# A change to a kernel

A Trainium2 kernel in Tile for eight cores. Each change is traced through the code before it is run; then its result is given, and at the end why.

## The inputs

From the reference program:

~~~python
D_MODEL = 2048
BATCH = 1
SEQ = 256
DEPTH = 2
HEAD_DIM = 128
HEADS_PER_MIXER = D_MODEL // HEAD_DIM // 4
D_MIX = 4 * HEADS_PER_MIXER * HEAD_DIM
Q_BLOCK = 128
GRID_W = 64
NORM_EPS = 1e-6
ROPE_THETA = 10000.0
A_HEADS = HEADS_PER_MIXER
A_HALF = HEAD_DIM // 2
B_HEADS = HEADS_PER_MIXER
B_Q_RANK = 512
B_KV_RANK = 256
B_NOPE = 128
B_ROPE = 64
B_V = HEAD_DIM
C_HEADS = HEADS_PER_MIXER
C_KV_HEADS = C_HEADS // 2
D_HEADS = HEADS_PER_MIXER
D_PATTERNS = ((128, 1), (512, 4), (2048, 16))
D_PAD = max(w // 2 for w, _ in D_PATTERNS)
REL_BUCKETS = 32
REL_MAX_DIST = 1024
REL_HEADS = A_HEADS + D_HEADS
FFN_HIDDEN = -(-(8 * D_MODEL) // (3 * 256)) * 256
A_W = A_HEADS * HEAD_DIM
C_QW = C_HEADS * HEAD_DIM
C_KVW = C_KV_HEADS * HEAD_DIM
D_W = D_HEADS * HEAD_DIM
IN_SIZES = (A_W, A_W, A_W, B_Q_RANK, B_KV_RANK, B_ROPE, C_QW, C_KVW, C_KVW, D_W, D_W, D_W)
IN_COLS = sum(IN_SIZES)
SPLIT_POINTS = tuple(sum(IN_SIZES[:i + 1]) for i in range(len(IN_SIZES) - 1))
def setup_float32(seed: int = 0) -> dict:
    key = jax.random.key(0)
    ks = jax.random.split(key, 18)
    f32 = jnp.float32
    def nrm(k, shape, scale):
        return jax.random.normal(k, shape, f32) * scale
    def gain(k, shape):
        return 1.0 + 0.02 * jax.random.normal(k, shape, f32)
    return {
        'x': nrm(ks[0], (BATCH, SEQ, D_MODEL), 1.0),
        'rel_bias': nrm(ks[1], (REL_BUCKETS, REL_HEADS), 0.5),
        'norm_mix_pre': gain(ks[2], (DEPTH, D_MODEL)),
        'norm_mix_post': gain(ks[3], (DEPTH, D_MODEL)),
        'norm_ffn_pre': gain(ks[4], (DEPTH, D_MODEL)),
        'norm_ffn_post': gain(ks[5], (DEPTH, D_MODEL)),
        'w_in': nrm(ks[6], (DEPTH, D_MODEL, IN_COLS), D_MODEL ** -0.5),
        'diff_lambda': nrm(ks[7], (DEPTH, 4, A_HALF), 0.1),
        'diff_subln': gain(ks[8], (DEPTH, HEAD_DIM)),
        'mla_q_norm': gain(ks[9], (DEPTH, B_Q_RANK)),
        'mla_kv_norm': gain(ks[10], (DEPTH, B_KV_RANK)),
        'mla_w_uq': nrm(ks[11], (DEPTH, B_Q_RANK, B_HEADS * (B_NOPE + B_ROPE)), B_Q_RANK ** -0.5),
        'mla_w_ukv': nrm(ks[12], (DEPTH, B_KV_RANK, B_HEADS * (B_NOPE + B_V)), B_KV_RANK ** -0.5),
        'gqa_q_norm': gain(ks[13], (DEPTH, HEAD_DIM)),
        'gqa_k_norm': gain(ks[14], (DEPTH, HEAD_DIM)),
        'w_out': nrm(ks[15], (DEPTH, D_MIX, D_MODEL), D_MIX ** -0.5),
        'w_gate_up': nrm(ks[16], (DEPTH, D_MODEL, 2 * FFN_HIDDEN), D_MODEL ** -0.5),
        'w_down': nrm(ks[17], (DEPTH, FFN_HIDDEN, D_MODEL), FFN_HIDDEN ** -0.5),
    }
def setup_float32(seed=0):
    import zlib
    import numpy as np
    out = dict(_drawn_inputs(seed))
    spreads = {}
    factors = {'norm_ffn_post': 3.565,
     'diff_subln': 8.936,
     'mla_q_norm': 8.0,
     'mla_kv_norm': 8.0,
     'gqa_q_norm': 8.0,
     'gqa_k_norm': 8.0}
    for name, (base, spread) in spreads.items():
        noise = np.random.default_rng([zlib.crc32(name.encode()), seed]).standard_normal(out[name].shape)
        drawn = base * np.exp(spread * noise) if base else spread * noise
        out[name] = jnp.asarray(drawn.astype(out[name].dtype))
    for name, factor in factors.items():
        out[name] = (out[name] * factor).astype(out[name].dtype)
    return out
def setup_inputs():
    return {k: jnp.asarray(v).astype(jnp.bfloat16) for k, v in setup_float32(0).items()}
~~~

## The kernel

This version passes the check below. Parts that the changes do not touch are left out, as marked.

~~~python
import math
import numpy as np
import ml_dtypes
import concourse.bass as bass
from concourse import mybir
BF = mybir.dt.bfloat16
F32 = mybir.dt.float32
ALU = mybir.AluOpType
ACT = mybir.ActivationFunctionType
AX = mybir.AxisListType
GROUPS = [list(range(8))]
EPS = 1e-6
NK = 16
def input_shard_spec():
    return {}
def _bf(a):
    return np.ascontiguousarray(np.asarray(a, np.float32).astype(ml_dtypes.bfloat16))
def _t5_bucket(rel):
    half, max_exact = 16, 8
    ret = np.where(rel > 0, half, 0)
    n = np.abs(rel)
    nf = np.maximum(n, max_exact).astype(np.float32)
    large = max_exact + (
        np.log((nf / np.float32(max_exact)).astype(np.float32)) / np.float32(math.log(1024 / max_exact))
        * np.float32(half - max_exact)
    ).astype(np.int32)
    large = np.minimum(large, half - 1)
    return ret + np.where(n < max_exact, n, large)
CB_COLS = ("ident", "anti", "mean", "perm", "stk", "stks", "sown", "soth", "s16")
def _consts():
# ... lines 31 to 33 left out
    mean = np.full((128, 128), 1.0 / 2048, np.float32)
    perm = (p[:, None] == (p ^ 32)[None, :]).astype(np.float32)
    stk = ((p[:, None] == (p % 64)[None, :]) & (p[:, None] < 64)).astype(np.float32)
    stks = ((p[:, None] == ((p % 64) ^ 32)[None, :]) & (p[:, None] < 64)).astype(np.float32)
# ... lines 38 to 42 left out
    sel16 = ((p[:, None] % 16) == np.arange(16)[None, :]).astype(np.float32)
    cbf = _bf(np.concatenate([ident, anti, mean, perm, stk, stks, sel_own, sel_oth, sel16], 1))
    tok = np.arange(256)
    def inv(dim):
        return (10000.0 ** (-np.arange(0, dim, 2, dtype=np.float32) / dim)).astype(np.float32)
    inv64 = inv(64)
    def cs(pos):
        a = pos.astype(np.float32)[:, None] * inv64[None, :]
        return np.cos(a).astype(np.float32), np.sin(a).astype(np.float32)
# ... lines 52 to 83 left out
def interleave(*gens):
    live = [[g, d] for g, d in gens]
    while live:
        for item in list(live):
            if item[1] > 0:
                item[1] -= 1
                continue
            try:
                next(item[0])
            except StopIteration:
                live.remove(item)
def kernel(tc, ins, outs):
# ... lines 96 to 100 left out
    d_oh = nc.inline_tensor(oh_np, name="c_oh")
    d_role = nc.inline_tensor(role_np, name="c_role")
    pid = nc.partition_id()
    b = pid % 2
    hd = pid // 2
    SP = nc.sync
    V, SC, GP, PE = nc.vector, nc.scalar, nc.gpsimd, nc.tensor
    x_in, out = ins["x"], outs[0]
    win, wout, wgu, wdn = ins["w_in"], ins["w_out"], ins["w_gate_up"], ins["w_down"]
    from contextlib import ExitStack
    with ExitStack() as st:
        cp = st.enter_context(tc.sbuf_pool(name="const", bufs=1))
        wp = st.enter_context(tc.sbuf_pool(name="wts", bufs=1))
        sp_ = st.enter_context(tc.sbuf_pool(name="act", bufs=1))
        pp = st.enter_context(tc.psum_pool(name="ps", bufs=1))
        dp = st.enter_context(tc.tile_pool(name="dr", bufs=1, space=bass.MemoryType.DRAM))
        def acc(shape, dtype=F32):
            return pp.tile(shape, dtype, name="ps_acc", tag="acc", bufs=4)
        def wk(shape, dtype=F32):
            return pp.tile(shape, dtype, name="ps_wk", tag="wk", bufs=4)
        cache = {}
        def S(name, shape, dtype):
            if name not in cache:
                cache[name] = sp_.tile(shape, dtype, name=name)
            return cache[name]
        _alt = {}
        def S2(name, shape, dtype, n=2):
            i = _alt.get(name, 0)
            _alt[name] = i + 1
            return S(f"{name}_{i % n}", shape, dtype)
        SYNC = mybir.DependencyInfo(mybir.DependencyClass.Sync, mybir.DependencyReason.DATA)
        gate = [None]
        def load(out_ap, in_ap):
            d = SP.dma_start(out=out_ap, in_=in_ap)
            if gate[0] is not None:
                tc.add_manual_dep(d.ins, gate[0].ins.name, SYNC, reason="load pacing")
            return d
        SC.preload_act_table_set("natural_log_exp_and_others")
        cbf = cp.tile([128, cbf_np.shape[1]], BF, name="cbf")
        xin = S("ysend1", [128, 2048], BF)[0:32, :]
        xf = wp.tile([128, 6, 2048], BF, name="xfull", tag="wd")
        SP.dma_start(out=cbf[:], in_=d_cbf[:, :])
        for t in range(2):
            SP.dma_start(out=xf[:, t, :], in_=x_in[0, 128 * t : 128 * t + 128, :])
        C = {}
        o = 0
        for n, w in zip(CB_COLS, (128,) * 6 + (32, 32, 16)):
            C[n] = cbf[:, o : o + w]
            o += w
        ident, mean = C["ident"], C["mean"]
        vecs = cp.tile([128, 128], BF, name="vecs")
        vnames = ["norm_mix_pre", "norm_mix_post", "norm_ffn_pre", "norm_ffn_post"]
        for i, n in enumerate(vnames):
            SC.dma_start(out=vecs[32 * i : 32 * i + 32, :], in_=ins[n].rearrange("l (k p) -> (l k) p", p=128))
        vecs2 = cp.tile([18, 128], BF, name="vecs2")
        role = cp.tile([128, 8], F32, name="role")
        oh = cp.tile([34, 512], BF, name="oh")
        tabc = cp.tile([34, 1], BF, name="tabc")
        lv = S("lv", [128, 512], BF)
        GP.dma_start(out=oh[:], in_=d_oh[bass.ds(b * 34, 34), :])
        V.memset(tabc[32:34, :], 1.0)
        GP.dma_start(out=tabc[0:32, :], in_=ins["rel_bias"][:, bass.ds(b * 4 + hd, 1)])
        GP.dma_start(out=role[:], in_=d_role[bass.ds(b * 128, 128), :])
        SC.dma_start(out=vecs2[0:8, :], in_=ins["mla_q_norm"].rearrange("l (k p) -> (l k) p", p=128))
        SC.dma_start(out=vecs2[8:12, :], in_=ins["mla_kv_norm"].rearrange("l (k p) -> (l k) p", p=128))
        SC.dma_start(out=vecs2[12:14, :], in_=ins["diff_subln"][:, :])
        SC.dma_start(out=vecs2[14:16, :], in_=ins["gqa_q_norm"][:, :])
        SC.dma_start(out=vecs2[16:18, :], in_=ins["gqa_k_norm"][:, :])
        W = {}
        def iv(l):
            return win[l].rearrange("(k p) c -> p k c", p=128)
        def ld_wcb(l):
            W["cb"] = wp.tile([128, NK, 256], BF, name=f"wcb{l}", tag="wcb")
            for c0, c1 in ((128, 1536), (0, 2368)) if l == 0 else ((0, 2368), (128, 1536)):
                load(W["cb"][:, :, c0 : c0 + 128], iv(l)[:, :, bass.ds(pid * 128 + c1, 128)])
        def ld_wqkv(l, j0=0, j1=3):
            if j0 == 0:
                W["qkv"] = wp.tile([128, NK, 384], BF, name=f"wqkv{l}", tag="wqkv")
            for j in range(j0, j1):
                load(W["qkv"][:, :, 128 * j : 128 * j + 128], iv(l)[:, :, bass.ds(b * 3392 + hd * 128 + 512 * j, 128)])
        def ld_u(l):
            W["uq"] = wp.tile([128, 4, 256], BF, name=f"uq{l}", tag="uq")
            load(W["uq"][:, :, 0:192], ins["mla_w_uq"][l].rearrange("(k p) c -> p k c", p=128)[:, :, bass.ds(hd * 192, 192)])
            W["ukv"] = wp.tile([128, 2, 256], BF, name=f"ukv{l}", tag="ukv")
            load(W["ukv"][:], ins["mla_w_ukv"][l].rearrange("(k p) c -> p k c", p=128)[:, :, bass.ds(hd * 256, 256)])
        def ld_wo(l):
            W["wo"] = wp.tile([128, 3, 2048], BF, name=f"wo{l}", tag="wo")
            load(W["wo"][:, 0, :], wout[l, bass.ds(b * 1536 + hd * 128, 128), :])
            load(W["wo"][:, 1, :], wout[l, bass.ds(hd * 128 + 512, 128), :])
            load(W["wo"][:, 2, :], wout[l, bass.ds(hd * 128 + 1024, 128), :])
        def ld_wgu(l, u):
            gv = wgu[l].rearrange("(k p) c -> p k c", p=128)
            if u == 0:
                W["gu"] = [wp.tile([128, 4, 1408], BF, name=f"wgu{l}_{i}", tag=f"wgu{i}") for i in range(4)]
            w = W["gu"][u // 2][:, 2 * (u % 2) : 2 * (u % 2) + 2]
            ks = slice(2 * u, 2 * u + 2)
            load(w[:, :, 0:704], gv[:, ks, bass.ds(pid * 704, 704)])
            load(w[:, :, 768:1408], gv[:, ks, bass.ds(pid * 704 + 5632, 640)])
            load(w[:, :, 704:768], gv[:, ks, bass.ds(pid * 704 + 6272, 64)])
        def ld_wd(l):
            W["d"] = wp.tile([128, 6, 2048], BF, name=f"wd{l}", tag="wd")
            for k0, k1 in ((0, 3), (3, 5)):
                load(
                    W["d"][:, k0:k1, :],
                    wdn[l, bass.ds(pid * 704 + 128 * k0, 128 * (k1 - k0)), :].rearrange("(k p) c -> p k c", p=128),
                )
            load(W["d"][0:64, 5, :], wdn[l, bass.ds(pid * 704 + 640, 64), :])
        ld_wcb(0)
        for t in range(2):
            load(xin[16 * t : 16 * t + 16, :], x_in[0, bass.ds(pid * 16 + 128 * t, 16), :])
        class Exchange:
            def __init__(self, early=False, **dsts):
                self.early, self.pend = early, {}
                self.es = ExitStack()
                self.cc = self.es.enter_context(
                    tc.collective(replica_groups=GROUPS, shared_outs=list(dsts.values()), sems=len(dsts))
                )
                self.slot = {n: (ap, self.cc.sems[i]) for i, (n, ap) in enumerate(dsts.items())}
            def wait(self, name):
                ap, sem, inc = self.pend.pop(name)
                self.cc.wait_inc(sem, inc, acquire=[ap])
            def send(self, name, src, prod, wait=True, **kw):
                ap, sem = self.slot[name]
                inc = self.cc.remote_dma_broadcast_einops(ap, src, remote_sem=sem, **kw)
                gate[0] = prod if self.early else self.cc.last_trigger
                self.pend[name] = (ap, sem, inc)
                if wait:
                    self.wait(name)
            def close(self):
                self.es.close()
        AG = dict(repeat="R p f -> S p R f")
        A2A = dict(rearrange="R (S i) c -> S (R i) c", sizes=dict(i=16))
        xT = sp_.tile([128, NK, 32], F32, name="xT")
        hT = [sp_.tile([128, 8, NK, 16], BF, name=f"hT{t}") for t in range(2)]
        cball = sp_.tile([128, 2, 8, 384], BF, name="cball")
        bufA, bufB = (sp_.tile([128, 2048], BF, name=n) for n in ("bufA", "bufB"))
        def hview(a):
            return a[:].rearrange("p (r k i) -> p r k i", r=8, k=NK)
        bufC = sp_.tile([128, 2048], BF, name="bufC")
# ... lines 240 to 243 left out
        epst = cp.tile([128, 1], F32, name="epst")
        V.memset(epst[:], EPS)
        PIN = {}
        def rsq(dst, src, scale=1.0, bias=None):
            SC.activation(dst, src, ACT.Ln, scale=scale, bias=epst[:] if bias is None else bias)
            PIN["rsq"] = SC.activation(dst, dst, ACT.Exp, scale=-0.5)
        def half(j, t):
            return S(f"Pad_{j}", [128, 2, 256], F32)[:, t, :].rearrange("p (k i) -> p k i", k=NK)
        def kbc(r):
            return r[:, None, :].to_broadcast([128, NK, 16])
        def fl(a):
            return a.rearrange("p r k i -> p r (k i)")
        def fl2(a):
            return a.rearrange("p k i -> p (k i)")
        pt1 = wk([128, 128], BF)
        PE.transpose(pt1[:], vecs[:], ident)
        gT = cp.tile([128, 4, 2, 16], F32, name="gT")
        V.tensor_copy(gT[:].rearrange("p a l k -> p (a l k)"), pt1[:])
        RB = [S(f"rad_{t}", [128, 128], F32) for t in range(2)]
        def first_h(t):
            ms = S(f"r{t}", [128, 16], F32)[:, 0:1]
            PIN["sq"] = SC.activation(xf[:, 2, :], xf[:, t, :], ACT.Square, accum_out=ms)
            for q in range(2):
                px = (acc if t else wk)([128, 8, 128], BF)
                for j in range(8):
                    k = 8 * q + j
                    PE.transpose(px[:, j, :], xf[:, t, 128 * k : 128 * k + 128], ident)
                dst = hT[t][:, :, 8 * q : 8 * q + 8, :].rearrange("p r k i -> p k r i")
                src = px[:].rearrange("p k (r i) -> p k r i", r=8)
                V.tensor_copy(dst, src)
        wg0 = [xf[:, 3 + i, :].rearrange("p (k c) -> p k c", k=NK) for i in range(3)]
        def fold_cb():
            w = W["cb"]
            def batch(eng, i, col, k0, n):
                ks = slice(k0, k0 + n)
                g = gT[:, 0, 0, ks][:, :, None].to_broadcast([128, n, 128])
                eng.tensor_tensor(wg0[i][:, ks, :], w[:, ks, col : col + 128], g, op=ALU.mult)
# ... lines 281 to 286 left out
            for k0 in range(8, 16, 2):
                batch(GP, 0, 0, k0, 2)
            batch(V, 0, 0, 0, 4)
            batch(V, 0, 0, 4, 4)
        def gained_x(t):
            if t:
                for k in range(NK):
                    SC.activation(hTl[t][:, :, k, :], hT[t][:, :, k, :], ACT.Copy, scale=gT[:, 0, 0, k : k + 1])
                return
            for q in range(2):
                ks = slice(8 * q, 8 * q + 8)
                g = gT[:, 0, 0, ks][:, None, :, None].to_broadcast([128, 8, 8, 16])
                V.tensor_tensor(hTl[t][:, :, ks, :], hT[t][:, :, ks, :], g, op=ALU.mult)
        def row_scale(t):
            ms = S(f"r{t}", [128, 16], F32)[:, 0:1]
            rsq(ms, ms, scale=1.0 / 2048)
            V.tensor_scalar(ms, ms, 2048.0, None, op0=ALU.mult)
            dg = S(f"Wad_{t}", [128, 256], BF)
            V.tensor_scalar(dg[:, 0:128], ident, ms, None, op0=ALU.mult)
            V.scalar_tensor_tensor(dg[:, 128:256], ident, ms, dg[:, 0:128], op0=ALU.mult, op1=ALU.subtract)
            pr = wk([128, 128])
            for a in range(2):
                PE.matmul(pr[:], lhsT=mean, rhs=dg[:, 128 * a : 128 * a + 128], start=(a == 0), stop=(a == 1))
            V.tensor_copy(RB[t][:], pr[:])
        def grow(n, l):
            return gT[:, vnames.index(n), l, :][:, :, None].to_broadcast([128, NK, 16])
        def stat(sq):
            pr = wk([128, 16])
            for k in range(NK):
                PE.matmul(pr[:], lhsT=mean, rhs=sq[:, k, :], start=(k == 0), stop=(k == NK - 1))
            return pr
        SXX = [S(f"sxx{t}", [128, 16], F32) for t in range(2)]
        def send_norm(ex, xg, pr_r, lo, t):
            rb = kbc(pr_r)
            hs = S(f"hs{t}", [128, NK, 16], BF)
            ph = PIN["hs"] = V.tensor_tensor(hs[:], xg, rb, op=ALU.mult)
            if lo:
                hf = half(0, t)
                V.tensor_tensor(hf, xg, rb, op=ALU.mult)
            ex.send(f"h{t}", fl2(hs[:]), ph, wait=not lo, **AG)
            if lo:
                hl = S(f"sqb{t}", [128, NK, 16], BF)
                ph = V.tensor_tensor(hl[:], hf, hs[:], op=ALU.subtract)
                ex.send(f"l{t}", fl2(hl[:]), ph, **AG)
                ex.wait(f"h{t}")
        ex = Exchange(early=True, **cbdst)
        def own_x():
            px = wk([128, NK, 32], BF)
            for k in range(NK):
                PE.transpose(px[:, k, :], xin[:, 128 * k : 128 * k + 128], ident[0:32, 0:32])
            for t in range(2):
                xs = xT[:, :, 16 * t : 16 * t + 16]
                V.tensor_copy(xs, px[:, :, 16 * t : 16 * t + 16])
                sq = S(f"sq{t}", [128, NK, 16], BF)
                SC.activation(sq[:], xs, ACT.Square)
                V.tensor_copy(SXX[t][:], stat(sq)[:])
        cf = cp.tile([128, 1024], F32, name="cf")
        caT, cbT, cosT, sinT = (cf[:, 256 * i : 256 * i + 256] for i in range(4))
        qtab = cp.tile([128, 128], F32, name="qtab")
        ld_u(0)
        def load_tables():
            load(cf[:], d_cf[:, :])
            load(qtab[:], d_qt[bass.ds(b * 128, 128), :])
        gT2 = cp.tile([128, 18], F32, name="gT2")
        gc = cp.tile([128, 4], BF, name="gc")
        gsw = cp.tile([128, 4], F32, name="gsw")
        def setup_gains():
            pt2 = wk([128, 18], BF)
            PE.transpose(pt2[:], vecs2[:], ident[0:18, 0:18])
            V.tensor_copy(gT2[:], pt2[:])
            V.tensor_copy(gc[:], gT2[:, 14:18])
            pgs = wk([128, 4])
            PE.matmul(pgs[:], lhsT=C["perm"], rhs=gc[:], start=True, stop=True)
            V.tensor_copy(gsw[:], pgs[:])
        isA, isD = role[:, 4:5], role[:, 5:6]
        def setup_hankel():
            vhl = S("vhl", [1, 2, 512], BF)
            pv = wk([1, 512])
            PE.matmul(pv[:], lhsT=tabc[:], rhs=oh[:], start=True, stop=True)
            vhl = S("vhl", [1, 2, 512], BF)
            V.tensor_copy(vhl[:, 0, :], pv[:])
            V.tensor_tensor(vhl[:, 1, :], pv[:], vhl[:, 0, :], op=ALU.subtract)
        def load_hankel():
            vhl = S("vhl", [1, 2, 512], BF)
            va = vhl[:]
            for t in range(2):
                for a in range(2):
                    src = bass.AP(
                        tensor=va.tensor, offset=va.offset + 512 * a + 128 - 128 * t, ap=[list(va.ap[0]), [1, 128], [1, 256]]
                    )
                    load(hank[:, t, a, :], src)
            lvl = ins["diff_lambda"].rearrange("l a d -> (l a d)")[None, :].to_broadcast([128, 512])
            load(lv[:], lvl)
        subg = cp.tile([128, 2], F32, name="subg")
        neglam = cp.tile([128, 2], F32, name="neglam")
        lvs = cp.tile([128, 2, 2], F32, name="lvs")
        lve = cp.tile([128, 2, 2], F32, name="lve")
        hank = cp.tile([128, 2, 2, 256], BF, name="hank")
        hankS = cp.tile([128, 2, 2, 256], BF, name="hankS")
        def setup_ad():
            lvm = S("uf_0", [128, 256], F32)[:].rearrange("p (l a d) -> p l a d", l=2, a=2)
            lvv = lv[:].rearrange("p (l a c d) -> p l a c d", l=2, a=2, c=2)
            GP.tensor_tensor(lvm, lvv[:, :, :, 0, :], lvv[:, :, :, 1, :], op=ALU.mult)
            V.tensor_reduce(lvs[:], lvm, axis=AX.X, op=ALU.add)
            SC.activation(lve[:], lvs[:], ACT.Exp)
            for l in range(2):
                li = 0.8 - 0.6 * math.exp(-0.3 * l)
                GP.tensor_tensor(neglam[:, l : l + 1], lve[:, l, 1:2], lve[:, l, 0:1], op=ALU.subtract)
                GP.tensor_scalar(neglam[:, l : l + 1], neglam[:, l : l + 1], -li, isA, op0=ALU.add, op1=ALU.mult)
                GP.tensor_scalar(subg[:, l : l + 1], gT2[:, 12 + l : 13 + l], 1.0 - li, isA, op0=ALU.mult, op1=ALU.mult)
                GP.tensor_tensor(subg[:, l : l + 1], subg[:, l : l + 1], isD, op=ALU.add)
            yield
        tabKA = cp.tile([128, 256], F32, name="tabKA")
        tabKB = cp.tile([128, 256], F32, name="tabKB")
        tabQA = cp.tile([128, 128], F32, name="tabQA")
        tabQB = cp.tile([128, 128], F32, name="tabQB")
        uqh = wp.tile([128, 4, 256], BF, name="uqh")
        uql = wp.tile([128, 4, 256], BF, name="uql")
        ukh = wp.tile([128, 2, 256], BF, name="ukh")
        ukl = wp.tile([128, 2, 256], BF, name="ukl")
        def prep(l):
            uq, ukv = W["uq"], W["ukv"]
            def fold(src, hi, lo, c0, n):
                for k in range(n):
                    g = gT2[:, c0 + k : c0 + k + 1]
                    SC.activation(hi[:, k, :], src[:, k, :], ACT.Copy, scale=g)
                    V.scalar_tensor_tensor(lo[:, k, :], src[:, k, :], g, hi[:, k, :], op0=ALU.mult, op1=ALU.subtract)
            fold(ukv, ukh, ukl, 8 + 2 * l, 2)
            V.tensor_copy(uq[:, :, 192:224], uq[:, :, 160:192])
            V.tensor_copy(uq[:, :, 224:256], uq[:, :, 128:160])
            GP.tensor_scalar(tabKA[:], caT, gT2[:, 16 + l : 17 + l], None, op0=ALU.mult)
            GP.tensor_scalar(tabKB[:], cbT, gsw[:, 2 + l : 3 + l], None, op0=ALU.mult)
            fold(uq, uqh, uql, 4 * l, 4)
            own = bass.ds(b * 128, 128)
            V.tensor_scalar(tabQA[:], caT[:, own], gT2[:, 14 + l : 15 + l], 128.0 ** -0.5, op0=ALU.mult, op1=ALU.mult)
            V.tensor_scalar(tabQB[:], cbT[:, own], gsw[:, l : l + 1], 128.0 ** -0.5, op0=ALU.mult, op1=ALU.mult)
        q0T = S("q0T", [128, 2, 128], BF)
        q1T = S("q1T", [128, 2, 128], BF)
        kT = S("kT", [128, 2, 128], BF)
        vT = S("vT", [128, 2, 128], BF)
        vad = S("vad", [128, 2, 128], BF)
        mixS = S("mixS", [128, 2, 128], BF)
        mixB = S("mixB", [128, 128], BF)
        mixC = S("mixC", [128, 128], BF)
        knh, knl = S("knh", [128, 2, 128], BF), S("knl", [128, 2, 128], BF)
        krh, krl = S("krh", [128, 2, 128], BF), S("krl", [128, 2, 128], BF)
        vb = S("vb", [128, 2, 128], BF)
        kob = S("kob", [128, 2, 128], BF)
        cvn = S("cvn", [128, 2, 128], BF)
        def proj(dst, w, col, src, first=True, last=True):
            for k in range(NK):
                PE.matmul(
                    dst, lhsT=w[:, k, col : col + 128], rhs=src[:, :, k, :], start=first and k == 0, stop=last and k == NK - 1
                )
        def in_cb(t, ex):
            cbs = S(f"cbs{t}", [128, 384], BF)
            w = W["cb"]
            pc = acc([128, 128])
            proj(pc[:], w, 0, hT[t])
            SC.copy(cbs[:, 0:128], pc[:])
            yield
            pb = acc([128, 128])
            proj(pb[:], w, 128, hT[t], True, False)
            yield
            proj(pb[:], w, 128, hTl[t], False, True)
            PIN["a"] = SC.copy(cbs[:, 128:256], pb[:])
            PIN["v"] = V.tensor_tensor(cbs[:, 256:384], pb[:], cbs[:, 128:256], op=ALU.subtract)
# ... lines 454 to 473 left out
        def in_ad(t, rb=None):
            w = W["qkv"]
            src = hT[t] if rb is None else hTl[t]
            p = acc([128, 3, 128])
            s = bass.ds(b if t == 0 else 1 - b, 1)
            proj(p[:, 0, :], w, 0, src)
            for i, qT in enumerate((q0T, q1T)):
                if rb is None:
                    V.tensor_scalar(qT[:, s, :], p[:, 0:1, :], role[:, i : i + 1], None, op0=ALU.mult)
                else:
                    V.scalar_tensor_tensor(
                        qT[:, s, :], p[:, 0:1, :], role[:, i : i + 1], rb[:, None, :], op0=ALU.mult, op1=ALU.mult
# ... lines 486 to 488 left out
            if rb is None:
                SC.copy(kT[:, t, :], p[:, 1, :])
            else:
                V.tensor_tensor(kT[:, t, :], p[:, 1, :], rb[:], op=ALU.mult)
            yield
            proj(p[:, 2, :], w, 256, src)
            if rb is None:
                SC.copy(vT[:, t, :], p[:, 2, :])
            else:
                V.tensor_tensor(vT[:, t, :], p[:, 2, :], rb[:], op=ALU.mult)
            pt = wk([128, 128], BF)
# ... lines 500 to 502 left out
        def ptrans(src, name):
            pt = wk([128, 2, 128], BF)
            for kbk in range(2):
                PE.transpose(pt[:, kbk, :], src[:, 128 * kbk : 128 * kbk + 128], ident)
            PT = S(name, [128, 2, 128], BF)
            V.tensor_copy(PT[:], pt[:])
            return PT
        def ad_attn(l, s):
            pl = acc([128, 2, 256])
            for m, qT in enumerate((q0T, q1T)):
                PE.matmul(pl[:, m, :], lhsT=qT[:, s, :], rhs=kT[:].rearrange("p t k -> p (t k)"), start=True, stop=False)
                for a in range(2):
                    PE.matmul(pl[:, m, :], lhsT=C["anti"], rhs=hankS[:, s, a, :], start=False, stop=(a == 1))
            yield
            nmx = S2("nmx", [128, 2], F32)
            V.tensor_reduce(nmx[:], pl[:], axis=AX.X, op=ALU.max, negate=True)
            P = S2("Pad", [128, 2, 256], F32)
            Z = S2("Zad", [128, 2], F32)
# ... lines 521 to 530 left out
            PT = ptrans(Wt, "PTad")
# ... lines 532 to 538 left out
            pr = wk([128, 128])
            PE.matmul(pr[:], lhsT=mean, rhs=osq[:], start=True, stop=True)
            rad = S2("rad", [128, 128], F32)
            rsq(rad[:], pr[:], bias=role[:, 3:4])
# ... lines 543 to 545 left out
        def open_mix():
            PIN["exo"] = Exchange(rvo=bufA[:], rw0=bufC[:, 0:1024], rw1=bufC[:, 1024:2048], h0=hdst["h0"], h1=hdst["h1"])
        def send_oth():
            open_mix()
            ysend = bufB
            for c in range(4):
                cs = slice(512 * c, 512 * c + 512)
                py = wk([128, 512])
                PE.matmul(py[:], lhsT=mixS[:, 1, :], rhs=W["wo"][:, 0, cs], start=True, stop=True)
                if c % 2:
                    pr = SC.copy(ysend[:, cs], py[:])
                else:
                    V.tensor_copy(ysend[:, cs], py[:])
            PIN["exo"].send("rvo", ysend[:], pr, **A2A)
            yield
        def keys(l, t):
# ... lines 562 to 566 left out
            cv = S2("cv", [128, 1, 128], BF)
            V.tensor_copy(ck[:], cball[:, t, bass.ds(hd // 2 + 4, 1), 0:128])
            PIN["kv"] = V.tensor_copy(cv[:], cball[:, t, bass.ds(hd // 2 + 6, 1), 0:128])
            sqc = S("sqc", [128, 128], BF)
            PIN["ka"] = SC.activation(sqc[:], ck[:, 0, :], ACT.Square, scale=4.0)
# ... lines 572 to 578 left out
                for i in range(2):
                    PE.matmul(
                        pk[:, 2 + j, :],
                        lhsT=C[n][0:64, :],
                        rhs=cball[0:64, t, 6, 128 + 128 * i : 256 + 128 * i],
                        start=(i == 0),
                        stop=(i == 1),
                    )
            yield
            pr = wk([128, 4, 128])
            for k in range(2):
                PE.matmul(pr[:, 0, :], lhsT=mean, rhs=sqk[:, k, :], start=(k == 0), stop=(k == 1))
            PE.matmul(pr[:, 1, :], lhsT=mean, rhs=sqc[:], start=True, stop=True)
            for k in range(2):
                PE.matmul(pr[:, 2, 0:1], lhsT=sqk[:, k, :], rhs=mean[:, 0:1], start=(k == 0), stop=(k == 1))
            pcs = pr[:, 3, :]
            PE.matmul(pcs, lhsT=C["perm"], rhs=ck[:, 0, :], start=True, stop=True)
            pcv = wk([128, 128], BF)
            PE.transpose(pcv[:], cv[:, 0, :], ident)
            rk = S("rk", [128, 257], F32)
            rsq(rk[:], pr[:].rearrange("p a c -> p (a c)")[:, 0:257])
            ts = slice(128 * t, 128 * t + 128)
            kr = S("kr", [128, 128], F32)
            ku = S("ku", [128, 128], F32)
            V.tensor_tensor(kr[:], pk[:, 2, :], cosT[:, ts], op=ALU.mult)
            V.tensor_tensor(ku[:], pk[:, 3, :], sinT[:, ts], op=ALU.mult)
            GP.tensor_tensor(kr[:], kr[:], ku[:], op=ALU.add)
            yield
            ko = S("ko", [128, 128], F32)
            kv = S("kv", [128, 128], F32)
            GP.tensor_tensor(ko[:], ck[:, 0, :], tabKA[:, ts], op=ALU.mult)
            V.tensor_tensor(kv[:], pcs, tabKB[:, ts], op=ALU.mult)
            V.tensor_tensor(ko[:], ko[:], kv[:], op=ALU.add)
            kn = S("kn", [128, 128], F32)
            V.tensor_tensor(kn[:], pk[:, 0, :], rk[:, 0:128], op=ALU.mult)
            V.tensor_tensor(kob[:, t, :], ko[:], rk[:, 128:256], op=ALU.mult)
            SC.copy(knh[:, t, :], kn[:])
            SC.copy(krh[:, t, :], kr[:])
            SC.activation(vb[:, t, :], pk[:, 1, :], ACT.Identity, scale=rk[:, 256:257])
            SC.copy(cvn[:, t, :], pcv[:])
            yield
            V.tensor_tensor(knl[:, t, :], kn[:], knh[:, t, :], op=ALU.subtract)
            V.tensor_tensor(krl[:, t, :], kr[:], krh[:, t, :], op=ALU.subtract)
            yield
        def bc_state():
            return S("rqn", [128, 2], F32), S("qob", [128, 128], BF)
        def queries(l):
            cqo = S("cqo", [128, 4, 256], BF)
            PIN["kv2"] = V.tensor_copy(cqo[:], cball[:, bass.ds(b, 1), 0:4, 128:384].rearrange("p o r c -> p (o r) c"))
            cq = S("cq", [128, 128], BF)
            V.tensor_copy(cq[:], cball[:, bass.ds(b, 1), bass.ds(hd, 1), 0:128].rearrange("p t o c -> p (t o c)"))
            sqq = S("lv", [128, 512], BF)[:].rearrange("p (a c) -> p a c", a=4)
            SC.activation(sqq, cqo[:, :, 0:128], ACT.Square, scale=2.0)
            sqc = S("sqcq", [128, 128], BF)
            PIN["sqcq"] = SC.activation(sqc[:], cq[:], ACT.Square, scale=4.0)
            rqn, qob = bc_state()
            pq = wk([128, 4, 128])
            pcs = pq[:, 2, :]
            PE.matmul(pcs, lhsT=C["perm"], rhs=cq[:], start=True, stop=True)
            qo = S("qo", [128, 128], F32)
            qu = S("qu", [128, 128], F32)
            GP.tensor_tensor(qo[:], cq[:], tabQA[:], op=ALU.mult)
            V.tensor_tensor(qu[:], pcs, tabQB[:], op=ALU.mult)
            V.tensor_tensor(qob[:], qo[:], qu[:], op=ALU.add)
            yield
            for j in range(2):
                for i, (w, c0) in enumerate(((uqh, 0), (uqh, 128), (uql, 0))):
                    for k in range(4):
                        PE.matmul(
                            pq[:, j, :],
                            lhsT=w[:, k, 128 * j : 128 * j + 128],
                            rhs=cqo[:, k, c0 : c0 + 128],
                            start=(i + k == 0),
                            stop=(i + k == 5),
                        )
            pr = pq[:, 3, 0:2]
            for k in range(4):
                PE.matmul(pr[:, 0:1], lhsT=sqq[:, k, :], rhs=mean[:, 0:1], start=(k == 0), stop=(k == 3))
            PE.matmul(pr[:, 1:2], lhsT=sqc[:], rhs=mean[:, 0:1], start=True, stop=True)
            rsq(rqn[:], pr)
            V.tensor_scalar(rqn[:, 0:1], rqn[:, 0:1], 192.0 ** -0.5, None, op0=ALU.mult)
            yield
            qnh, qnl = S("qnh", [128, 128], BF), S("qnl", [128, 128], BF)
            qrh, qrl = S("qrh", [128, 128], BF), S("qrl", [128, 128], BF)
            SC.copy(qnh[:], pq[:, 0, :])
            qr = S("qr", [128, 128], F32)
            V.tensor_tensor(qr[:], pq[:, 1, :], qtab[:], op=ALU.mult)
            V.tensor_tensor(qnl[:], pq[:, 0, :], qnh[:], op=ALU.subtract)
            SC.copy(qrh[:], qr[:])
            V.tensor_tensor(qrl[:], qr[:], qrh[:], op=ALU.subtract)
            yield
        def f2(a):
            return a[:].rearrange("p t k -> p (t k)")
        def attend(pl, scale_ap, v, dst, nm):
            mx = S(nm + "mx", [128, 1], F32)
            V.tensor_reduce(mx[:], pl[:], axis=AX.X, op=ALU.max, negate=True)
            V.tensor_tensor(mx[:], mx[:], scale_ap, op=ALU.mult)
            P = S(nm + "P", [128, 256], F32)
            Z = S(nm + "Z", [128, 1], F32)
            SC.activation(P[:], pl[:], ACT.Exp, bias=mx[:], scale=scale_ap, accum_out=Z[:])
            yield
            V.reciprocal(Z[:], Z[:])
            Wt = S(nm + "W", [128, 256], BF)
            V.tensor_scalar(Wt[:], P[:], Z[:], None, op0=ALU.mult)
            yield
            PT = ptrans(Wt, nm + "PT")
            yield
            po = wk([128, 128])
            for kbk in range(2):
                PE.matmul(po[:], lhsT=v[:, kbk, :], rhs=PT[:, kbk, :], start=(kbk == 0), stop=(kbk == 1))
            SC.copy(dst, po[:])
            yield
        def c_attn():
            rqn, qob = bc_state()
            pl = wk([128, 256])
            PE.matmul(pl[:], lhsT=qob[:], rhs=f2(kob), start=True, stop=True)
            yield
            yield from attend(pl, rqn[:, 1:2], cvn, mixC[:], "c")
        def b_attn():
            rqn, _ = bc_state()
            qnh, qnl = S("qnh", [128, 128], BF), S("qnl", [128, 128], BF)
            qrh, qrl = S("qrh", [128, 128], BF), S("qrl", [128, 128], BF)
            pl = wk([128, 256])
            lt = [(qnh, knh), (qnh, knl), (qnl, knh), (qrh, krh), (qrh, krl), (qrl, krh)]
            for i, (q_, k_) in enumerate(lt):
                PE.matmul(pl[:], lhsT=q_[:], rhs=f2(k_), start=(i == 0), stop=(i == len(lt) - 1))
            yield
            yield from attend(pl, rqn[:, 0:1], vb, mixB[:], "b")
        def chain(*gs):
            for g in gs:
                yield from g
        def both(g0, g1, lag):
            n = 0
            live = [g0, g1]
            while live:
                for g in list(live):
                    if g is g1 and n < lag and g0 in live:
                        continue
                    try:
                        next(g)
                    except StopIteration:
                        live.remove(g)
                n += 1
                yield
        def post(get_pY, l, which, t, nxt, ex, lo):
# ... lines 724 to 758 left out
            xg = half(1, t)
            with tc.issue_after(mx.ins):
                V.tensor_tensor(xg, xs, grow(*nxt), op=ALU.mult)
            ex = ex or PIN["exf"]
# ... lines 763 to 770 left out
        def gate_up(t):
            wg = W["gu"]
            actT = S(f"actT{t}", [128, 6, 128], BF)
            def gu(dst, col):
                for k in range(NK):
                    PE.matmul(
                        dst, lhsT=wg[k // 4][:, k % 4, col : col + 128], rhs=hT[t][:, :, k, :], start=(k == 0), stop=(k == NK - 1)
                    )
            def silu(dst, pgv, puv, shape):
                sl = S("cP" if _alt.setdefault("sl", 0) % 2 else "bP", [128, 256], F32)[:].rearrange("p (a c) -> p a c", a=2)
                _alt["sl"] += 1
                slv = sl[0 : shape[0]] if len(shape) == 3 else sl[0 : shape[0], 0, :]
                if len(shape) == 3:
                    slv = sl[:, 0 : shape[1], :]
                SC.activation(slv, pgv, ACT.Exp, scale=-1.0)
                V.tensor_scalar(slv, slv, 1.0, None, op0=ALU.add)
                V.reciprocal(slv, slv)
                V.tensor_tensor(slv, pgv, slv, op=ALU.mult)
                V.tensor_tensor(dst, slv, puv, op=ALU.mult)
# ... lines 790 to 804 left out
        def down(l, t):
            actT = S(f"actT{t}", [128, 6, 128], BF)
            ysend = S(f"ysend{t}", [128, 2048], BF)
            rv = bufC if t == 0 else bufA
            dst = dict(rv0=rv[:, 0:1024], rv1=rv[:, 1024:2048])
            if l == 1:
                dst["of"] = hdst[f"h{t}"]
            elif t == 0:
                dst.update(h0=hdst["h0"], l0=hdst["l0"])
            else:
                dst.update(h1=hdst["h1"], l1=hdst["l1"], **cbdst)
            ex = PIN["exf"] = Exchange(**dst)
            py = [acc([128, 512]) for _ in range(4)]
            def mm(c, ks):
                for k in ks:
                    kp = 128 if k < 5 else 64
                    PE.matmul(
                        py[c][:],
                        lhsT=actT[0:kp, k, :],
                        rhs=W["d"][0:kp, k, 512 * c : 512 * c + 512],
                        start=(k == 0),
                        stop=(k == 5),
                    )
            mm(0, range(4))
            mm(1, range(4))
            for c in range(4):
                mm(c, range(4, 6) if c < 2 else range(6))
                cs = slice(512 * c, 512 * c + 512)
                if c % 2:
                    pr = PIN["da"] = SC.copy(ysend[:, cs], py[c][:])
                    hs = slice(512 * c - 512, 512 * c + 512)
                    ex.send(f"rv{c // 2}", ysend[:, hs], pr, **A2A)
                else:
                    PIN["dv"] = V.tensor_copy(ysend[:, cs], py[c][:])
            return rv
        def sel(rv):
            pY = wk([128, NK, 16])
            for k in range(NK):
                PIN["sel"] = PE.matmul(pY[:, k, :], lhsT=rv[:, 128 * k : 128 * k + 128], rhs=C["s16"], start=True, stop=True)
            return pY
        def run(g):
            for _ in g:
                pass
        def final(t):
            yield from post(lambda: sel(RV[t]), 1, "norm_ffn_post", t, None, None, False)
            xb = S(f"sqb{t}", [128, NK, 16], BF)[:].rearrange("p k i -> p (k i)").rearrange("p (j i q) -> p j i q", j=2, i=16)
            V.tensor_copy(xb, xT[:, :, 16 * t : 16 * t + 16].rearrange("p (q j) i -> p j i q", j=2))
            yield
            yield
            on = S(f"hs{t}", [128, NK, 16], BF)[:].rearrange("p k i -> p (k i)")
            po2 = wk([128, 256], BF)
            for j in range(2):
                PE.transpose(po2[:, 128 * j : 128 * j + 128], xb[:, j].rearrange("p i q -> p (i q)"), ident)
            po = V.tensor_copy(on, po2[:])
            yield
            ofv = hdst[f"h{t}"]
            PIN["exf"].send("of", on, po, **AG)
            PIN["exf"].close()
            dst = out[0, 128 * t : 128 * t + 128, :].rearrange("(r i) (q c) -> (i q) r c", r=8, q=8)
            SP.dma_start(out=dst, in_=ofv)
            yield
        def mix_sel(t, rvo, rvw):
            pY = wk([128, NK, 16])
            s2 = slice(16 * t, 16 * t + 16)
            for k in range(NK):
                ks = slice(128 * k, 128 * k + 128)
                PE.matmul(pY[:, k, :], lhsT=rvo[:, ks], rhs=C["soth"][:, s2], start=True, stop=False)
                PE.matmul(pY[:, k, :], lhsT=rvw[:, ks], rhs=C["sown"][:, s2], start=False, stop=True)
            return pY
        RV = [None, None]
        load_tables()
        ld_wqkv(0, 0, 1)
        first_h(0)
        first_h(1)
        with tc.issue_after(PIN["sq"].ins):
            fold_cb()
        row_scale(0)
        row_scale(1)
        in_cb0(ex)
        setup_hankel()
        ex.close()
        with tc.issue_after(PIN["v"].ins), tc.issue_after(PIN["a"].ins), tc.issue_after(PIN["p"].ins):
            setup_gains()
            gained_x(0)
            gained_x(1)
            A0, A1 = in_ad(0, RB[0]), in_ad(1, RB[1])
            next(A0)
            next(A1)
            prep(0)
            own_x()
        ld_wqkv(0, 1, 3)
        load_hankel()
        with tc.issue_after(PIN["v"].ins), tc.issue_after(PIN["a"].ins), tc.issue_after(PIN["p"].ins):
            run(setup_ad())
            for sl in range(2):
                GP.tensor_copy(hankS[:, sl : sl + 1], hank[:, bass.ds(b if sl == 0 else 1 - b, 1)])
        ld_wo(0)
        for u in range(6):
            ld_wgu(0, u)
        for l in range(2):
            rvo = bufA
            rvw = bufC
            att = both(c_attn(), b_attn(), 0)
            ads = both(chain(ad_attn(l, 1), send_oth()), ad_attn(l, 0), 1)
            if l == 0:
                bc = chain(keys(l, 0), both(keys(l, 1), queries(l), 0), att)
                for _ in range(5):
                    next(bc)
                with tc.issue_after(PIN["kv2"].ins), tc.issue_after(PIN["sqcq"].ins):
                    interleave((bc, 0), (chain(both(A0, A1, 0), ads), 2))
                order = [(mixC[:], 2), (mixB[:], 1), (mixS[:, 0, :], 0)]
            else:
                bc = both(keys(l, 1), queries(l), 0)
                next(bc)
                with tc.issue_after(PIN["kv"].ins), tc.issue_after(PIN["ka"].ins):
                    interleave((chain(bc, att), 0), (chain(AD1, ads), 0))
                order = [(mixC[:], 2), (mixB[:], 1), (mixS[:, 0, :], 0)]
            ysw = S("ysend0", [128, 2048], BF)
            pys = [acc([128, 512]) for _ in range(4)]
            for i, (lh, j) in enumerate(order):
                for c in range(4):
                    PE.matmul(
                        pys[c][:], lhsT=lh, rhs=W["wo"][:, j, 512 * c : 512 * c + 512], start=(i == 0), stop=(i == 2)
                    )
            for c in range(4):
                cs = slice(512 * c, 512 * c + 512)
                if c % 2:
                    pr = SC.copy(ysw[:, cs], pys[c][:])
                    PIN["exo"].send(f"rw{c // 2}", ysw[:, 512 * c - 512 : 512 * c + 512], pr, **A2A)
                else:
                    V.tensor_copy(ysw[:, cs], pys[c][:])
            if l == 0:
                ld_wgu(0, 6)
                ld_wgu(0, 7)
            exh = PIN["exo"]
            nf = ("norm_ffn_pre", l)
            run(post(lambda: mix_sel(0, rvo, rvw), l, "norm_mix_post", 0, nf, exh, False))
            with tc.issue_after(PIN["hs"].ins), tc.issue_after(PIN["st"].ins), tc.issue_after(PIN["r2"].ins):
                run(post(lambda: mix_sel(1, rvo, rvw), l, "norm_mix_post", 1, nf, exh, False))
            exh.close()
            ld_wd(l)
            if l == 0:
                ld_wcb(1)
                ld_u(1)
            run(gate_up(0))
            RV[0] = down(l, 0)
            if l == 0:
                nm = ("norm_mix_pre", 1)
                ld_wqkv(1)
                ld_wo(1)
                interleave((gate_up(1), 0), (post(lambda: sel(RV[0]), 0, "norm_ffn_post", 0, nm, None, True), 4))
                PIN["exf"].close()
                RV[1] = down(l, 1)
                ld_wgu(1, 0)
                with tc.issue_after(PIN["dv"].ins), tc.issue_after(PIN["da"].ins):
                    prep(1)
                run(in_cb(0, PIN["exf"]))
                g = post(lambda: sel(RV[1]), 0, "norm_ffn_post", 1, nm, None, True)
                next(g)
                with tc.issue_after(PIN["sel"].ins):
                    interleave((g, 0), (in_ad(0), 0))
                run(in_cb(1, PIN["exf"]))
                PIN["exf"].close()
                for u in range(1, 8):
                    ld_wgu(1, u)
                AD1 = in_ad(1)
                next(AD1)
                next(AD1)
                run(keys(1, 0))
            else:
                interleave((gate_up(1), 0), (final(0), 4))
                RV[1] = down(l, 1)
                run(final(1))
~~~

## The check

Each version is built for the chip and then run in the instruction-level simulator with its race detector on. The run must end, and the outputs must be finite and agree with the reference within bounds. A version can fail by a data race, a semaphore race, a deadlock, NaN or inf, wrong values, a read of memory that it has not written, or a refusal by the build. The simulator fills memory that was never written with NaN and refuses most reads of bytes that still belong to an earlier tile. Tile gives a tile its slot at its first write; tiles of one tag take their slots in the order in which the code first writes them, while other ready work may be reordered; a deadlock over slots is found when the kernel is built. The race detector takes semaphore waits and drains, with what follows from them, as order. Queue order serves between TensorE's matmuls and transposes, except in the row-tile case below; on another engine it does not order a compute instruction's write after an earlier compute instruction's read, whatever the distance. It also counts as data races, when nothing orders them, two engines on one PSUM bank and 32-partition quadrant, reads included; two matmuls from different row tiles of one tiling mode into one bank and quadrant; and two Pool instructions in which different Q7 cores both read or both write the same 16 partitions, the cores being counted from each operand's start partition. A wait on an engine's compute instruction covers its earlier compute instructions. Most reads of SBUF or PSUM bytes last written under another tensor's name are refused, padding included.

## Change 1, to the kernel above

~~~diff
--- before.py
+++ after.py
@@ -634,7 +634,7 @@
             rqn, qob = bc_state()
             pq = wk([128, 4, 128])
             pcs = pq[:, 2, :]
-            PE.matmul(pcs, lhsT=C["perm"], rhs=cq[:], start=True, stop=True)
+            PIN["pcq"] = PE.matmul(pcs, lhsT=C["perm"], rhs=cq[:], start=True, stop=True)
             qo = S("qo", [128, 128], F32)
             qu = S("qu", [128, 128], F32)
             GP.tensor_tensor(qo[:], cq[:], tabQA[:], op=ALU.mult)
@@ -891,13 +891,8 @@
             next(A0)
             next(A1)
             prep(0)
-            own_x()
         ld_wqkv(0, 1, 3)
         load_hankel()
-        with tc.issue_after(PIN["v"].ins), tc.issue_after(PIN["a"].ins), tc.issue_after(PIN["p"].ins):
-            run(setup_ad())
-            for sl in range(2):
-                GP.tensor_copy(hankS[:, sl : sl + 1], hank[:, bass.ds(b if sl == 0 else 1 - b, 1)])
         ld_wo(0)
         for u in range(6):
             ld_wgu(0, u)
@@ -910,8 +905,12 @@
                 bc = chain(keys(l, 0), both(keys(l, 1), queries(l), 0), att)
                 for _ in range(5):
                     next(bc)
-                with tc.issue_after(PIN["kv2"].ins), tc.issue_after(PIN["sqcq"].ins):
+                with tc.issue_after(PIN["kv2"].ins), tc.issue_after(PIN["sqcq"].ins), tc.issue_after(PIN["pcq"].ins):
+                    run(setup_ad())
+                    for sl in range(2):
+                        GP.tensor_copy(hankS[:, sl : sl + 1], hank[:, bass.ds(b if sl == 0 else 1 - b, 1)])
                     interleave((bc, 0), (chain(both(A0, A1, 0), ads), 2))
+                    own_x()
                 order = [(mixC[:], 2), (mixB[:], 1), (mixS[:, 0, :], 0)]
             else:
                 bc = both(keys(l, 1), queries(l), 0)
~~~

### Trace

1. The diff, hunk by hunk.
 - Hunk 1: the `perm` matmul of `queries` is kept as `PIN["pcq"]`. It touches `pq` (tag `wk`) and nothing else.
 - Hunk 2: `own_x()`, `setup_ad()` and the two `hankS` copies leave the setup phase. They touch `xT`, `SXX`, `sq0`, `sq1`, `xin`, `lv`, `uf_0`, `lvs`, `lve`, `neglam`, `subg`, `hank`, `hankS` and three `wk` tiles.
 - Hunk 3: the `l == 0` block gains `issue_after(PIN["pcq"].ins)`. `setup_ad` and the `hankS` copies now come after the five `next(bc)` calls and before `interleave`; `own_x` comes after `interleave`.

2. Does `PIN["pcq"]` exist when it is read? `bc = chain(keys(l, 0), both(keys(l, 1), queries(l), 0), att)`. The printed part of `keys` has four yields: after the `pk` matmuls, after `GP.tensor_tensor(kr...)`, after `SC.copy(cvn...)`, and the last. Calls 1 to 4 therefore stop in `keys(0, 0)`. Call 5 ends it and enters `both` with `n = 0` and `lag = 0`, so `keys(0, 1)` runs to its first yield and then `queries(0)` runs to its own. That first segment holds `PIN["kv2"]`, `PIN["sqcq"]` and now `PIN["pcq"]`, all before its `yield`. The name is set. Lines 562 to 566 and 572 to 578 of `keys` are left out, but the block already read `PIN["sqcq"]` from the same segment.

3. Can the new PE edge close a cycle? Every PE instruction in the block would be queued behind `pcq`, which is traced earlier. `pcq` needs `cq`, `C["perm"]` and a `wk` slot for `pq`. The `wk` tiles just before it are `pk`, `pr` and `pcv` of `keys(0, 0)` and `pk` of `keys(0, 1)`. The first three have all their readers traced in calls 1 to 5, ahead of the block, so a slot can be freed for `pq` without any instruction inside the block. No edge runs back to `pcq`; no cycle arises.

4. `own_x` in its new place. It reads `xin`, a view of `S("ysend1")[0:32]`, filled by the two `load(xin[...])` calls. The printed later writer of that tile is `down(l, 1)` through `S(f"ysend{t}")`, reached only after both mix `post` calls. So `xin` still holds x here. `xT` is written by `V.tensor_copy(xs, px...)`; its printed readers outside `own_x` are `post` (`xs`) and `final`, both later. Its three `wk` tiles (`px` at 16·32·2 = 1024 bytes, and two `stat` tiles) come after all tiles of `interleave`, and each is consumed inside `own_x`. This move closes on the printed `run(post(...))` calls that follow it. `post` itself is partly left out.

5. `hankS` in its new place. `hank` is written by `load(hank[:, t, a, :], src)` in `load_hankel()`, still traced earlier. The printed reader is `rhs=hankS[:, s, a, :]` in `ad_attn`, which first runs inside `interleave`, after the copies. Both slots, `sl` 0 and 1, are filled first. Tile draws the dependencies from these tile accesses, so the write precedes the read.

6. `setup_ad` in its new place: which bytes does it read? `lvv = lv[:].rearrange("p (l a c d) -> p l a c d", ...)`, where `lv = S("lv", [128, 512], BF)`. `load_hankel` fills it with `load(lv[:], lvl)`, the 512 values of `diff_lambda` on every partition. Does anyone write this tile between that load and the moved read? `queries` has:
 `sqq = S("lv", [128, 512], BF)[:].rearrange("p (a c) -> p a c", a=4)`
 `SC.activation(sqq, cqo[:, :, 0:128], ACT.Square, scale=2.0)`.
 `S` returns `cache[name]`, so `sqq` is the very same tile, all 512 columns of it. By step 2 this activation is traced during call 5, ahead of the moved `run(setup_ad())`. In the old order `setup_ad` came first and the overwrite was harmless. Nothing reloads `lv` in between.

7. Is that a race or an unwritten read? Tile tracks accesses per tile: the ACT square is ordered after the load, and the GpSimd multiply after the square. The bytes are written, under the name of the same tile. So neither refusal applies; the data is simply the wrong data, in order on every schedule.

8. Sizes that follow. Rank r's columns 128:256 of `cball` come from `pid * 128 + 1536`; three times `A_W` = 512 gives 1536, so ranks 0 to 3 carry the 512 B query columns. The weights have scale 2048^-0.5 and x has unit scale with gains near 1, so `cqo` entries are about unit normal. `in_cb0` is left out, but a row normalisation there would change rms by only a few percent. Hence `sqq` is about 4z², with mean 4.
 For (l, a), the columns are chunk k = 2l + a; c splits its 128 tokens into two halves of 64. `lvm` multiplies token d by token 64 + d: mean 4·4 = 16. `lvs` sums 64 of them: about 64·16 = 1024, with spread near 16·sqrt(8)·8 = 362. Intended values would be sums of 64 products of 0.1-scale draws, below 1 in size.

9. `SC.activation(lve[:], lvs[:], ACT.Exp)` then takes exp of about 1024. Fp32 exp overflows above about 88.7. All four chunks, l = 0 and 1, are of this size on essentially all partitions, so `lve` is inf.
 Next, `GP.tensor_tensor(neglam..., lve[:, l, 1:2], lve[:, l, 0:1], op=ALU.subtract)` is inf minus inf, which is NaN. The following `add -li, mult isA` keeps NaN, even where `isA` is 0. Could saturation to a finite maximum happen instead? The Trainium skill describes exp as overflowing far positive but prints no finite cap; with one, the difference would be 0 or huge, and lambda still wrong. Inf is the plain fp32 reading.

10. Does it reach further? The use of `neglam` lies in the left-out lines of `ad_attn`, so its exact path is not followed. The inf in `lve` and the NaN in `neglam` already stand in instructions that are printed in full.

11. Remaining accesses. `subg` reads `gT2` and `role`, both intact. `uf_0` is written by `lvm` and read at once by the reduce. `sqq` itself is only read by `setup_ad`, so the later `pr` matmuls in `queries` still get correct squares.

12. Weighing. Steps 2 to 5 show no build fault, cycle or missing write. Step 6 is certain on every schedule: `lv` holds squared queries when the lambda setup reads it. By steps 8 and 9 the first visible sign should be inf in `lve`, then NaN in `neglam`; finite wrong values would be the second possibility, should exp be capped. The forecast is a failure by non-finite values.

Verdict before the run: it produces NaN or inf (chance of passing: 3 in 100).

### Result

The version produced NaN or inf.

~~~text
concourse.bass_interp.WorkerFailure: Worker process crashed during simulation: 2 (exit code 1), 3 (exit code 1), 4 (exit code 1), 5 (exit code 1), 6 (exit code 1), 7 (exit code 1), 8 (exit code 1)
Worker 2 raised bass_rust.NonfiniteError: dt.float32@lvs_177_set:[[4, 128], [1, 4]]_acted has 512 nonfinite elements, 100%
(The other workers' errors are in this exception's `raised`, and on stderr.)
~~~

## Trying a fix

Step 6 found it: `sqq` takes tile `lv` before the moved `setup_ad` reads it. In the message, `lvs` with 128 rows of 4 is the input of the `ACT.Exp`; all 512 results are nonfinite. `sqq` needs other storage; `ysend0` is allocated and idle in `queries`.

~~~diff
--- before.py
+++ after.py
@@ -628,5 +628,5 @@
             cq = S("cq", [128, 128], BF)
             V.tensor_copy(cq[:], cball[:, bass.ds(b, 1), bass.ds(hd, 1), 0:128].rearrange("p t o c -> p (t o c)"))
-            sqq = S("lv", [128, 512], BF)[:].rearrange("p (a c) -> p a c", a=4)
+            sqq = S("ysend0", [128, 2048], BF)[:, 0:512].rearrange("p (a c) -> p a c", a=4)
             SC.activation(sqq, cqo[:, :, 0:128], ACT.Square, scale=2.0)
             sqc = S("sqcq", [128, 128], BF)
~~~

`lv` then keeps `diff_lambda` until `setup_ad`. The squares in `ysend0` are last read by the `pr` matmuls of `queries`, before `ysw` writes that tile; in layer 1 the sends of `down(0, 0)` are traced before the Square, and Tile orders the accesses as written. No space is added. The risks are a left-out line that keeps data in `ysend0`, and a second fault of the moved code that the NaN hid. Both look small, so a pass is likely. Chance of passing: 85 in 100.

The patched version passed the check.

The run confirms that separate storage for `sqq` ends the non-finite result and that the moved code passes; the patched version was not run on a chip. It cures the fault and keeps every move of the change. It gives up the independence of `sqq` from `ysend0`: in layer 1 the Square comes after the reads of that tile by the sends of `down(0, 0)`. That no left-out line keeps data in `ysend0` stays likely only.

## Why change 1 failed

The deciding rule is from the code: `S` returns `cache[name]`, so one name is one tile, and a later write replaces the value. In the kernel before the change `setup_ad` was traced before `queries`, so Tile held the Square behind the read. A chip would be harmed too (not run): the code orders the overwrite before the read, so lambda comes from squared queries whatever exp does on overflow.

The trace in hindsight. Step 1 is wrong where it says that the `perm` matmul touches `pq` and nothing else, since it also reads `cq` and `C["perm"]`, as step 3 states. Its list for hunk 2 also leaves out `gT2` and `role`, which `setup_ad` reads, as step 11 states. Step 6 decided it, and the arithmetic of step 8 holds on recount. The failing run settles step 9's doubt about a finite cap, for the simulator only; it stopped at the Exp, so the NaN in `neglam` was not reached. Steps 2 and 3 rest partly on left-out lines of `keys`, where `pk` is allocated; step 4 on `post`; step 8 on `in_cb0`. The patched version leaves the moves of `own_x`, `setup_ad` and the `hankS` copies as they are, and passed with them.

To carry over. When a setup read is moved later past code already traced, check every cached buffer name it reads for a reuse as scratch in between; Tile orders the accesses as written, so the moved read simply sees the later value.
